# A change to a kernel

A Trainium2 kernel in Tile. Each change is traced through the code before it is run; then its result is given, and at the end why.

## The inputs

From the reference program:

~~~python
D_MODEL = 1024
BATCH = 1
SEQ = 128
DEPTH = 1
DEC_BATCH = 1
DEC_SEQ = 512
PAST_LEN = 128
GRID_W = 64
HEAD_DIM = 64
H_A = 8
H_B = 8
KV_B = 2
G_B = H_B // KV_B
W_A = H_A * HEAD_DIM
W_B = H_B * HEAD_DIM
KV_W_B = KV_B * HEAD_DIM
MIX_WIDTH = W_A + W_B
IN_WIDTH = 3 * W_A + W_B + 2 * KV_W_B
NA_ROWS = 8
NA_COLS = 16
SWA_WINDOW = 128
BLOCK = 128
D_FF = 2816
ROPE_THETA = 10000.0
EPS = 1e-6
NEG_INF = -1e30
kernel_name = 'hybrid_natten_swa_diffusion_step'
_first_inputs = setup_inputs
_narrow_inputs = setup_inputs
~~~

The reference program's inputs, by name, type and shape:

~~~text
x_prompt: float32 [1, 128, 1024]
x_sample: float32 [1, 512, 1024]
cache_a_k: float32 [1, 1, 128, 8, 64]
cache_a_v: float32 [1, 1, 128, 8, 64]
cache_b_k: float32 [1, 1, 128, 2, 64]
cache_b_v: float32 [1, 1, 128, 2, 64]
c: float32 [1, 1024]
c_ctx: float32 [1024]
w_mod: float32 [1, 1024, 6144]
b_mod: float32 [1, 6144]
g_mix_pre: float32 [1, 1024]
g_mix_post: float32 [1, 1024]
g_ffn_pre: float32 [1, 1024]
g_ffn_post: float32 [1, 1024]
w_in: float32 [1, 1024, 2304]
rpb_a: float32 [1, 8, 15, 31]
sink_b: float32 [1, 2, 4]
g_grp_a: float32 [1, 512]
g_grp_b: float32 [1, 512]
w_out: float32 [1, 1024, 1024]
w_up: float32 [1, 1024, 5632]
conv_w: float32 [1, 3, 5632]
conv_b: float32 [1, 5632]
w_down: float32 [1, 2816, 1024]
~~~

## The kernel

This version passes the check below. Parts that the changes do not touch are left out, as marked.

~~~python
from contextlib import ExitStack
import concourse.bass as bass
import concourse.tile as tile
from concourse import mybir
from concourse._compat import with_exitstack
from concourse.masks import make_identity
F32 = mybir.dt.float32
F32R = mybir.dt.float32r
ACTF = mybir.ActivationFunctionType
ALU = mybir.AluOpType
AX = mybir.AxisListType
D = 1024
KD = 8
T = 640
NP = 128
FF = 2816
NF = 22
EPS = 1e-6
NEG = -8e30
NU = 10
@with_exitstack
def trunk_kernel(
# ... lines 23 to 29 left out
):
    nc = tc.nc
    xp = x_prompt[0]
    xs = x_sample[0]
# ... lines 34 to 41 left out
    yp = y_prompt[0]
    ys = y_sample[0]
    wmod = w_mod[0]
    win = w_in[0]
    wout = w_out[0]
    wup = w_up[0]
    wdn = w_down[0]
    cp_ = ctx.enter_context(tc.tile_pool(name="const", bufs=1))
    up_ = ctx.enter_context(tc.tile_pool(name="u", bufs=NU))
    ws_ = ctx.enter_context(tc.tile_pool(name="ws", bufs=1))
    wr_ = ctx.enter_context(tc.tile_pool(name="wr", bufs=2))
    pp_ = ctx.enter_context(tc.tile_pool(name="p", bufs=6))
    fp_ = ctx.enter_context(tc.tile_pool(name="fp", bufs=2))
    qp_ = ctx.enter_context(tc.tile_pool(name="q", bufs=2))
    pt_ = ctx.enter_context(tc.tile_pool(name="pt", bufs=6))
    sm_ = ctx.enter_context(tc.tile_pool(name="sm", bufs=17))
    dr_ = ctx.enter_context(tc.tile_pool(name="dr", bufs=1, space=bass.MemoryType.DRAM))
    psg = ctx.enter_context(tc.tile_pool(name="psg", bufs=2, space=bass.MemoryType.PSUM))
    pss = ctx.enter_context(tc.tile_pool(name="pss", bufs=2, space=bass.MemoryType.PSUM))
    pst = ctx.enter_context(tc.tile_pool(name="pst", bufs=2, space=bass.MemoryType.PSUM))
    pso = ctx.enter_context(tc.tile_pool(name="pso", bufs=2, space=bass.MemoryType.PSUM))
    def const(shape, name, dt=F32):
        return cp_.tile(shape, dt, tag=name, name=name)
    def U(shape, name, dt=F32):
        return up_.tile(shape, dt, tag="u", name=name)
    wsn = [0]
    def WS(shape, name, i=None):
        if i is None:
            i = wsn[0] = 1 - wsn[0]
        return ws_.tile(shape, F32, tag=f"ws{i}", name=name)
    def PB(shape, name, dt=F32):
        return pp_.tile(shape, dt, tag="p", name=name)
    def FP(shape, name, dt=F32):
        return fp_.tile(shape, dt, tag="fp", name=name)
    def QT(shape, name, dt=F32):
        return qp_.tile(shape, dt, tag="q", name=name)
    def PT(shape, name, dt=F32):
        return pt_.tile(shape, dt, tag="pt", name=name)
    def SM(shape, name):
        return sm_.tile(shape, F32, tag="sm", name=name)
    PSB = {"g": psg, "s": pss, "t": pst, "o": pso}
    def PS(kind, name):
        return PSB[kind].tile([128, 512], F32, tag=kind, name=name)
    def f(ap):
        return ap.bitcast(F32)
    def act(out, in_, func=ACTF.Copy, **kw):
        return nc.scalar.activation(out=out, in_=in_, func=func, **kw)
    def tt(out, a, b, op, eng=None):
        return (eng or nc.vector).tensor_tensor(out=out, in0=a, in1=b, op=op)
    def ts(out, a, s1, s2, op0, op1=None, eng=None):
        e = eng or nc.vector
        if op1 is None:
            return e.tensor_scalar(out=out, in0=a, scalar1=s1, scalar2=None, op0=op0)
        return e.tensor_scalar(out=out, in0=a, scalar1=s1, scalar2=s2, op0=op0, op1=op1)
    def stt(out, a, s, b, op0, op1):
        return nc.vector.scalar_tensor_tensor(out=out, in0=a, scalar=s, in1=b, op0=op0, op1=op1)
    def split(hi, lo, src):
        act(hi, src)
        tt(lo, src, f(hi), ALU.subtract)
    def mm(out, l, r, start, stop, **kw):
        return nc.tensor.matmul(out, l, r, start=start, stop=stop, skip_group_check=True, **kw)
    def mm3(out, lh, ll, rh, rl, start, stop):
        mm(out, lh, rh, start, False)
        mm(out, lh, rl, False, False)
        mm(out, ll, rh, False, stop)
    ident = const([128, 128], "ident")
    sel = const([128, 2], "sel")
    T1 = const([128, 104], "T1")
    T2 = const([128, 176], "T2")
    cpad = const([128, KD, 32], "cpad")
    G1 = const([128, KD, 2], "G1")
    S1 = const([128, KD, 2], "S1")
    G2 = const([128, KD, 2], "G2")
    S2 = const([128, KD, 2], "S2")
    ones = const([128, 2], "ones")
    nhalf = const([128, 1], "nhalf")
    sink = const([128, 8], "sink")
    nsink = const([128, 8], "nsink")
    wmsk = const([128, 1152], "wmsk")
    rA = const([128, 5], "rA")
    rB = const([128, 5], "rB")
    ssA = const([128, 5], "ssA")
    ssB = const([128, 5], "ssB")
    W_MODT, W_C, W_CC, W_GM, W_GF, W_GA, W_GB, W_GMP, W_GFP = 0, 48, 56, 64, 72, 80, 84, 88, 96
    def rstd(ss, n, name):
        v = SM([128, 1], name + "v")
        ts(v, ss, 1.0 / n, EPS, ALU.mult, ALU.add, eng=nc.gpsimd)
        r = SM([128, 1], name + "r")
        tt(r, v, nhalf, ALU.pow, eng=nc.gpsimd)
        return r
    manual = ExitStack()
    manual.enter_context(tc.manual_schedule())
    make_identity(nc, ident)
    nc.vector.memset(ones, 1.0)
    nc.vector.memset(nhalf, -0.5)
    nc.vector.memset(ssA, 0.0)
    nc.vector.memset(ssB, 0.0)
    nc.vector.memset(cpad, 0.0)
    rp = FP([8, 15, 31], "rp")
    nc.scalar.dma_start(out=rp, in_=rpb_a[0])
    rows1 = FP([128, 128], "rows1")
    xp_ = [PT([128, 2, D], f"xs{t}") for t in range(3)]
    xt = [xp_[t // 2][:, t % 2, :] for t in range(5)]
    xsj = xs.rearrange("(r j c) d -> j r c d", r=8, j=8, c=8)
    for t in range(4):
        for jj in range(2):
            nc.sync.dma_start(out=xt[t][jj * 64:jj * 64 + 64, :], in_=xsj[2 * t + jj])
    nc.sync.dma_start(out=xt[4], in_=xp)
    for src, o, n in (
        (c_ctx.rearrange("(a b) -> a b", b=128), W_CC, 8),
        (c[0].rearrange("(a b) -> a b", b=128), W_C, 8),
        (b_mod[0].rearrange("(a b) -> a b", b=128), W_MODT, 48),
        (g_mix_pre[0].rearrange("(a b) -> a b", b=128), W_GM, 8),
        (g_ffn_pre[0].rearrange("(a b) -> a b", b=128), W_GF, 8),
        (g_grp_a[0].rearrange("(a b) -> a b", b=128), W_GA, 4),
        (g_mix_post[0].rearrange("(a b) -> a b", b=128), W_GMP, 8),
        (g_ffn_post[0].rearrange("(a b) -> a b", b=128), W_GFP, 8),
    ):
        nc.sync.dma_start(out=rows1[o:o + n, :], in_=src)
    for kv in range(2):
        nc.sync.dma_start(
# ... lines 163 to 168 left out
    PW = 48
# ... lines 170 to 173 left out
    def rev(ap, o, n):
        return bass.AP(tensor=ap.tensor, offset=ap.offset + 14 * 31 + o, ap=[list(ap.ap[0]), [-31, 15], [1, n]])
    ts(rpx[0][:, :, 15:31], rev(rp, 7, 16), 8.0, None, ALU.mult)
    ts(rpx[1][:, :, 8:39], rev(rp, 0, 31), 8.0, None, ALU.mult)
    scr = dr_.tile([2, 16, 120, PW], F32, name="scr")
    ftab = dr_.tile([2, 16, 120 * 32], F32, name="ftab")
    wm = {}
    vw = {}
    def load_wm(st):
        for i, o in enumerate((0, D)):
            t = U([128, KD, 256], f"wm{st}_{i}")
            nc.sync.dma_start(
                out=t, in_=wmod[:, o + st * 256:o + st * 256 + 256].rearrange("(k p) f -> p k f", p=128))
            wm[st, i] = t
    def load_vw(st):
        w = WS([128, 2, 512], "vw")
        nc.sync.dma_start(
            out=w, in_=win[st * 256:st * 256 + 256, 1024:1536].rearrange("(k p) f -> p k f", p=128))
        vw[st] = w
    def load_scr():
        for v in range(2):
            nc.sync.dma_start(
                out=scr[v].rearrange("q (h a) w -> h q (a w)", h=8),
                in_=rpx[v].rearrange("p a w -> p (a w)").unsqueeze(1).to_broadcast([8, 16, 720]),
            )
    def load_ftab():
        for v in range(2):
            sv = scr[v, 0]
            nc.sync.dma_start(
                out=ftab[v].rearrange("q (a k) -> q a k", k=32),
                in_=bass.AP(tensor=sv.tensor, offset=sv.offset + 15, ap=[[120 * PW - 1, 16], [PW, 120], [1, 32]]),
            )
    traw = {}
    def load_traw(h):
        traw[h] = t = PB([128, 2, 256], f"traw{h}")
        for v in range(2):
            for jj in range(2):
                fv = ftab[v]
                nc.sync.dma_start(
                    out=t[jj * 64:jj * 64 + 64, v, :],
                    in_=bass.AP(tensor=fv.tensor, offset=fv.offset + jj * 8 * 3840 + h * 480,
                                ap=[[32, 8], [3840, 8], [1, 256]]))
# ... lines 216 to 224 left out
    def x_norm(t):
        junk = wr_.tile([128, D], F32R, tag="wh", name="junk")
        ss = SM([128, 1], "ssx")
        act(junk, xt[t], ACTF.Square, accum_out=ss)
        r = rstd(ss, D, "rx")
        ts(xt[t], xt[t], r, None, ALU.mult)
    def x_trans(t):
        for kb in range(2):
            ps = PS("st"[kb], "pxs")
            for i in range(4):
                k = kb * 4 + i
                nc.tensor.transpose(ps[:, i * 128:i * 128 + 128], xt[t][:, k * 128:k * 128 + 128], ident)
            dst = xnT[kb][:, :, t * 128:t * 128 + 128]
            src = ps.rearrange("p (k t) -> p k t", k=4)
            if kb:
                nc.vector.tensor_copy(dst, src)
            else:
                act(dst, src)
    x_norm(0)
    x_norm(1)
    x_trans(0)
    x_norm(2)
    x_trans(1)
    ps = PS("o", "psr1")
    nc.tensor.transpose(ps[:, 0:104], rows1[0:104, :], ident[0:104, 0:104])
    nc.vector.tensor_copy(T1, ps[:, 0:104])
    x_norm(3)
    x_trans(2)
    x_norm(4)
    x_trans(3)
    for t_, o in ((0, W_CC), (1, W_C)):
        act(cpad[:, :, t_], T1[:, o:o + 8], ACTF.Silu)
    ts(nsink, sink, -1.0, None, ALU.mult, eng=nc.gpsimd)
    def ada_mm(ps_, chunks, c0, n):
        for k in range(KD):
            g = k % 4
            nc.tensor.matmul(
                ps_[32 * g:32 * g + 32, c0:c0 + n], cpad[:, k, :], chunks(k),
                start=(k < 4), stop=(k >= 4), tile_position=(0, 32 * g), skip_group_check=True,
            )
    def ada_sb(ps_):
        m = FP([128, 512], "m_sb")
        act(m, ps_)
        return m
    def ada_cols(m, lst, kind="g"):
        ps_ = PS(kind, "pscol")
        for i in range(4):
            nc.tensor.matmul(ps_[:, 2 * i:2 * i + 2], m[:, i * 128:i * 128 + 128], sel[:, 0:2], start=True, stop=True)
        for i0, n, Gt, St, k0, bcol, gcol in lst:
            pv = ps_[:, 2 * i0:2 * i0 + 2 * n].rearrange("p (k t) -> p k t", t=2)
# ... lines 275 to 285 left out
    hxH, hxL = hx[:, 0], hx[:, 1]
    def hh(k, lo, s):
        return (hL if lo else hH)[k // 4][:, k % 4, s]
    pv_ = [None] * 5
    vwt = {}
    VS = [slice(512, 640), None, slice(64, 192), slice(192, 320), slice(320, 448)]
    VO = (0, 2, 3, 4, 1)
    def ada1(st):
        ps = PS("o", "psada")
        for i in range(2):
            ada_mm(ps, lambda k, i=i: wm[st, i][:, k, :], 256 * i, 256)
        m = ada_sb(ps)
        ada_cols(m, [(0, 2, None, S1, 2 * st, 2 * st, 0), (2, 2, G1, None, 2 * st, 8 + 2 * st, W_GM)], "s")
    def vw_split(st):
        wh = wr_.tile([128, 2, 512], F32R, tag="wh", name="vwh")
        wl = wr_.tile([128, 2, 512], F32R, tag="wl", name="vwl")
        split(wh, wl, vw[st])
        vwt[st] = (wh, wl)
    def hidden(st):
        kb = st // 2
# ... lines 306 to 317 left out
    def va_mm(t, k):
        wh, wl = vwt[k // 2]
        l_ = (hxH[:, k, :], hxL[:, k, :]) if t == 1 else (hh(k, 0, VS[t]), hh(k, 1, VS[t]))
        mm3(pv_[t], l_[0], l_[1], wh[:, k % 2, :], wl[:, k % 2, :], k == 0, k == KD - 1)
    def va_k(k):
        if k == 0:
            for t, kd in zip(VO, "ggost"):
                pv_[t] = PS(kd, "psv")
        for t in VO:
            va_mm(t, k)
# ... lines 328 to 357 left out
        def perm(n, o, v, j0, nj, p0, p1):
            def run():
                b_ = traw[h][p0:p1, v, :]
                src = bass.AP(tensor=b_.tensor, offset=b_.offset + 7 * 32 + j0 * 8,
                              ap=[list(b_.ap[0]), [8, nj], [-32, 8], [1, 8]])
                dst = tb[p0:p1, o:o + nj * 64].rearrange("p (j r c) -> p j r c", r=8, c=8)
                e = perm_engs[n % len(perm_engs)]
                act(dst, src) if e is nc.scalar else e.tensor_copy(dst, src)
            return run
# ... lines 367 to 375 left out
    def wtile(src, f0):
        w = WS([128, KD, 128], "wst")
        nc.sync.dma_start(out=w, in_=src[:, f0:f0 + 128].rearrange("(k p) f -> p k f", p=128))
        wh = wr_.tile([128, KD, 128], F32R, tag="wh", name="wh")
        wl = wr_.tile([128, KD, 128], F32R, tag="wl", name="wl")
        split(wh, wl, w)
        return wh, wl
    class Stream:
        def __init__(self, srcs):
            self.srcs, self.w, self.s, self.nl, self.ns, self.nt = srcs, {}, {}, 0, 0, 0
        def load(self):
            if self.nl < len(self.srcs):
                w = self.w[self.nl] = WS([128, KD, 128], "wst", 0)
                for o, n, f0 in self.srcs[self.nl]:
                    nc.sync.dma_start(
                        out=w[:, :, o:o + n], in_=win[:, f0:f0 + n].rearrange("(k p) f -> p k f", p=128))
                self.nl += 1
        def split(self):
            if self.ns < len(self.srcs):
                wh = wr_.tile([128, KD, 128], F32R, tag="wh", name="wh")
                wl = wr_.tile([128, KD, 128], F32R, tag="wl", name="wl")
                split(wh, wl, self.w.pop(self.ns))
                self.s[self.ns] = (wh, wl)
                self.ns += 1
                self.load()
        def take(self):
            self.nt += 1
            return self.s.pop(self.nt - 1)
# ... lines 404 to 407 left out
    def splits(*parts):
        for h_, l_, s_ in parts:
            act(h_, s_)
        for h_, l_, s_ in parts:
            tt(l_, s_, f(h_), ALU.subtract)
    pend = []
    def flush():
        now, pend[:] = pend[:], []
        for fn in now:
            fn()
    def tgemm(w, ch):
        wh, wl = w
        ps_ = PS("g", "psg")
        s_ = slice(ch * 320, ch * 320 + 320)
        sd = side_gen(ps_[:, 320:450], m128)
# ... lines 423 to 432 left out
    RW = [slice(0, 64), slice(64, 128)]
    def scores(ps_, q, e, qs, kt, ks, W):
        r = RW[e]
        mm(ps_[:, 0:W], q[r, 0, qs], kt[r, 0, ks:ks + W], True, False)
        mm(ps_[:, 0:W], q[r, 0, qs], kt[r, 1, ks:ks + W], False, False)
        mm(ps_[:, 0:W], q[r, 1, qs], kt[r, 0, ks:ks + W], False, True)
    def k_ctx(kt, src, step, cnt):
        def dst(i):
            v = kt[:, i, :]
            return bass.AP(tensor=v.tensor, offset=v.offset, ap=[list(v.ap[0]), [step, cnt], [1, 128]])
        split(dst(0), dst(1), src.unsqueeze(1).to_broadcast([128, cnt, 128]))
    def prompt_k_out(kp, dst):
        pt = PS("t", "pst")
        nc.tensor.transpose(pt[:, 0:128], kp, ident)
        ko = FP([128, 128], "ko")
        nc.vector.tensor_copy(ko, pt[:, 0:128])
        nc.scalar.dma_start(out=dst, in_=ko)
    QK = {}
    def qk_gen(p):
# ... lines 452 to 463 left out
        QK[p] = (q, kt, vc)
        def part(o, src):
            n = src.shape[-1]
            return kt[:, 0, o:o + n], kt[:, 1, o:o + n], src
        w = stream.take()
        pt = PS("t", "pst")
# ... lines 470 to 475 left out
        def last():
            splits(part(704, ps3[:, 0:192]), part(1024, ps3[:, 192:320]))
            nc.vector.tensor_copy(cc[:, 2], ps3[:, 192:320])
            pend.append(lambda: prompt_k_out(cc[:, 2], nak[:, p * 128:p * 128 + 128]))
        pend.append(last)
    def soft1(ps_, W, tab, init):
        pb = PB([128, 512], "P")
        nm = SM([128, 1], "nm")
        nc.vector.tensor_tensor_reduce(
            out=pb[:, 0:W], in0=ps_[:, 0:W], in1=tab, scale=-0.125, scalar=init,
            op0=ALU.add, op1=ALU.min, accum_out=nm)
        sm = SM([128, 1], "smx")
        act(pb[:, 0:W], pb[:, 0:W], ACTF.Exp, scale=-1.0, bias=nm, accum_out=sm)
        return pb, nm, sm
    def soft2(pb, nm, sm, W, es, e):
        if es is not None:
            tt(sm, sm, es, ALU.add)
        rc = SM([128, 1], "rc")
        nc.vector.reciprocal(out=rc, in_=sm)
        ts(pb[:, 0:W], pb[:, 0:W], rc, None, ALU.mult, eng=nc.vector) if not e else act(pb[:, 0:W], pb[:, 0:W], scale=rc)
    def sink_exp(nm, hd):
        es = SM([128, 1], "es")
        act(es, sink[:, hd:hd + 1], ACTF.Exp, bias=nm)
        return es
    def pv_mm(ob, seq):
        c_, v, ph, pl = seq[0]
        mm(ob[:, c_], v, ph, True, False)
        for c2, v2, ph2, pl2 in seq[1:]:
            mm(ob[:, c2], v2, ph2, False, False)
            mm(ob[:, c2], v2, pl2, False, False)
        mm(ob[:, c_], v, pl, False, True)
    def o_sum(o, ob, e, N):
        s = RW[e]
        act(o[s, 0:N], ob[s])
        tt(o[s, 0:N], ob[RW[1 - e]], o[s, 0:N], ALU.add)
    def o_put(o, N, dH, dL, view, t0, ss):
        act(dH, view(o[:, 0:N]))
        tt(dL, view(o[:, 0:N]), f(dH), ALU.subtract)
        sqt = PB([128, 512], "sqt")
        act(jview(sqt) if view is jsrc else sqt[:, 0:N], view(o[:, 0:N]), ACTF.Square)
        nt = N // 128
        yield 0.22 * nt
        ps_ = PS("o", "psst")
        for t in range(nt):
            nc.tensor.matmul(ps_[:, 2 * t:2 * t + 2], sqt[:, t * 128:t * 128 + 128], ones, start=True, stop=True)
        yield 0.0
        tt(ss[:, t0:t0 + nt], ss[:, t0:t0 + nt], ps_[:, 0:2 * nt:2], ALU.add)
    KS = [(0, 320), (192, 384), (448, 384), (704, 320)]
    TS_ = [(576, 320), (320, 384), (192, 384), (0, 320)]
    TP = [(64, 192, 0), (0, 128, 256), (128, 256, 0), (0, 128, 192)]
    jview = lambda t: t.rearrange("p (r j c) -> p j r c", j=8, r=8)
    jsrc = lambda t: t.rearrange("p (j r c) -> p j r c", j=8, r=8)
    def natten_jobs(p):
# ... lines 529 to 557 left out
        def fin():
            vc = QK[p][2]
            o = PB([128, 512], "o32")
            for e in range(2):
                ob = PS("o", "psO")
                h = 2 * p + e
                V = lambda t: Vt[h // 4][:, t, h % 4, :, :].rearrange("p s d -> p (s d)")
                B = lambda a, b, n: tuple(x[:, a:b:n, :] for x in pts[e])
                pv_mm(ob, [
                    (slice(0, 512), vc[:, e, :, :].rearrange("p s d -> p (s d)"), *B(2, 12, 3)),
                    (slice(0, 256), V(2), *B(1, 4, 2)),
                    (slice(128, 384), V(3), *B(4, 7, 2)),
                    (slice(256, 512), V(4), *B(7, 10, 2)),
                    (slice(0, 128), V(1), *B(0, 1, 1)),
                    (slice(384, 512), V(1), *B(10, 11, 1)),
                ])
                yield 0.0 if e else 1.5
                o_sum(o, ob, e, 512)
            yield 0.0
            yield from o_put(o, 512, jview(oa[0][:, p, 128:640]), jview(oa[1][:, p, 128:640]), jsrc, 1, ssA)
        for i in range(4):
            for e in range(2):
                yield tile_job(i, e), (fin if (i, e) == (3, 1) else None)
    def prompt_job(qkt, ko, V, dst, ss, sk):
        t_ = []
        def job():
# ... lines 584 to 624 left out
        def fin():
            t = t_[0]
            ob = PS("o", "psO")
            for e in range(2):
                cs_ = slice(e * 128, e * 128 + 128)
                pv_mm(ob, [(cs_, V(e), t[:, 0, cs_], t[:, 1, cs_])])
            yield 0.0
            o = PB([128, 512], "o32")
            for e in range(2):
                o_sum(o, ob[:, e * 128:e * 128 + 128], e, 128)
            yield 0.0
            yield from o_put(o, 128, *dst(), lambda x: x, 0, ss)
        return job(), fin
    def stat(ss, dst):
        v = SM([128, 5], "stv")
        ts(v, ss, 1.0 / 512, EPS, ALU.mult, ALU.add, eng=nc.gpsimd)
        tt(dst, v, nhalf.to_broadcast([128, 5]), ALU.pow, eng=nc.gpsimd)
    m128 = T2[:, 0:128]
    sides = []
    def side_load(i=1):
        if sides and sides[0][1] is None:
            cb = sides[0][0]
            w = sides[0][1] = WS([128, KD, 128], "wms", i)
            nc.sync.dma_start(
                out=w, in_=wmod[:, cb * 128:cb * 128 + 128].rearrange("(k p) f -> p k f", p=128))
    def side_gen(ps_, m_, ahead=True):
        if not sides:
            return
        cb, w = sides.pop(0)
        what, k = cb // 8, cb % 8
        ada_mm(ps_, lambda k_: w[:, k_, :], 0, 128)
        yield 0.5
        act(m_, ps_[:, 0:128])
        if ahead:
            side_load()
        yield 0.0
        nc.tensor.matmul(ps_[:, 128:130], m_, sel[:, 0:2], start=True, stop=True, skip_group_check=True)
        yield 0.11
        bb = T1[:, cb:cb + 1].to_broadcast([128, 2])
        if what == 3:
            tt(S2[:, k, :], ps_[:, 128:130], bb, ALU.add)
        else:
            tmp = SM([128, 2], "gtmp")
            tt(tmp, ps_[:, 128:130], bb, ALU.add)
            if what == 4:
                ts(G2[:, k, :], tmp, 1.0, T1[:, W_GF + k:W_GF + k + 1], ALU.add, ALU.mult)
            else:
                gc = (W_GMP if what == 2 else W_GFP) + k
                ts((G1 if what == 2 else S1)[:, k, :], tmp, T1[:, gc:gc + 1], None, ALU.mult)
        yield 0.0
# ... lines 675 to 727 left out
    def vbt(t, kv):
        return (vb1 if t < 3 else vb2)[:, t % 3, kv, :]
    def put_vb(t, src):
        d = (vb1 if t < 3 else vb2)[:, t % 3, :, :].rearrange("p h (s d) -> p h s d", s=2)
        split(d[:, :, 0, :], d[:, :, 1, :], src.rearrange("p (h d) -> p h d", h=2))
    def rope(src, o, n, dH, dL):
        mask = [i ^ 16 for i in range(32)]
        rx = FP([128, 2, 320], "rx")
        x_, sh = rx[:, 0, 0:n], rx[:, 1, 0:n]
        tt(x_, src, cs[:, 0, o:o + n], ALU.mult)
        nc.vector.stream_shuffle(sh, src, mask)
        tt(sh, sh, cs[:, 1, o:o + n], ALU.mult)
        tt(x_, x_, sh, ALU.add)
        js = slice(o // 64, (o + n) // 64)
        split(jview(dH)[:, js], jview(dL)[:, js], x_.rearrange("p (j r c) -> p j r c", r=8, c=8))
# ... lines 743 to 760 left out
        pt = PS("t", "pstb")
        nc.tensor.transpose(pt[:, 0:128], ccb[:, 0], ident)
        def last():
            rope(p1[:, 0:192], 320, 192, dH, dL)
            split(kbt[:, 0, 768:896], kbt[:, 1, 768:896], p1[:, 192:320])
            nc.vector.tensor_copy(kbp, p1[:, 192:320])
            k_ctx(kbt, pt[:, 0:128], 640, 2)
            put_vb(5, ccb[:, 1])
            pend.append(lambda: prompt_k_out(kbp, nbk))
        pend.append(last)
    def vb_gen():
# ... lines 772 to 777 left out
        def a():
            act(vv[:, 5:8], p1[:, 0:192].rearrange("p (j r c) -> p j r c", j=3, r=8))
            act(vbT[:, 512:640], p1[:, 192:320])
            pend.append(b)
        def b():
            pt = PS("t", "pstb")
            for t in range(4):
                nc.tensor.transpose(pt[:, t * 128:t * 128 + 128], vbT[:, t * 128:t * 128 + 128], ident)
            pend.append(lambda: c_(pt))
        def c_(pt):
            for t in range(4):
                put_vb(1 + t, pt[:, t * 128:t * 128 + 128])
            pt2 = PS("t", "pstb")
            nc.tensor.transpose(pt2[:, 0:128], vbT[:, 512:640], ident)
            pend.append(lambda: d_(pt2))
        def d_(pt2):
            put_vb(0, pt2[:, 0:128])
            vbo = FP([128, 128], "vbo")
            nc.vector.tensor_copy(vbo, pt2[:, 0:128])
            nc.scalar.dma_start(out=nbv, in_=vbo)
        pend.append(a)
    QB = {}
    def qb_gen(g):
        q = QB[g] = QT([128, 2, T], f"qb{g}", F32R)
        w = stream.take()
        p0 = yield from tgemm(w, 0)
        dH, dL = q[:, 0, 0:512], q[:, 1, 0:512]
        pend.append(lambda: rope(p0[:, 0:320], 0, 320, dH, dL))
        p1 = yield from tgemm(w, 1)
        def last():
            rope(p1[:, 0:192], 320, 192, dH, dL)
            split(q[:, 0, 512:640], q[:, 1, 512:640], p1[:, 192:320])
        pend.append(last)
    KB = [(0, 384), (0, 512), (256, 512), (384, 384)]
    MO = [128, 512, 640, 0]
    TW = [(0, None, 1, 2), (0, 1, 2, 3), (3, 0, 1, 2), (2, 0, 1, None)]
    def window_jobs(g):
# ... lines 815 to 844 left out
        def fin():
            o = PB([128, 512], "o32")
            for kv in range(2):
                ob = PS("o", "psO")
                B = lambda a, b, n: tuple(x[:, a:b:n, :] for x in pts[kv])
                pv_mm(ob, [
                    (slice(0, 512), vbt(5, kv), *B(0, 16, 4)),
                    (slice(0, 256), vbt(1, kv), *B(2, 6, 3)),
                    (slice(0, 384), vbt(2, kv), *B(3, 10, 3)),
                    (slice(128, 512), vbt(3, kv), *B(7, 14, 3)),
                    (slice(256, 512), vbt(4, kv), *B(11, 15, 3)),
                ])
                yield 0.0 if kv else 1.7
                o_sum(o, ob, kv, 512)
            yield 0.0
            yield from o_put(o, 512, ob_[0][:, g, 128:640], ob_[1][:, g, 128:640], lambda x: x, 1, ssB)
# ... lines 861 to 863 left out
    def load_wo(grp, half, name):
        H = U([128, 4, 512], name + "H", F32R)
        L = U([128, 4, 512], name + "L", F32R)
# ... lines 867 to 883 left out
    Y = {}
    drained = []
    def wa_gen(half):
        H, L = load_wo(0, half, f"wa{half}")
# ... lines 888 to 905 left out
    def v_put(t):
        for i in range(2):
            src = pv_[t][:, i * 256:i * 256 + 256].rearrange("p (h d) -> p h d", d=64)
            split(Vt[i][:, t, :, 0, :], Vt[i][:, t, :, 1, :], src)
        if t == 0:
            vo = FP([128, 512], "vo")
            nc.vector.tensor_copy(vo, pv_[0])
            nc.scalar.dma_start(out=nav, in_=vo)
# ... lines 914 to 932 left out
    sides.extend([cb, None] for cb in list(range(24, 40)) + list(range(16, 24)))
    side_load()
    oa = [U([128, 4, T], f"oa{i}", F32R) for i in range(2)]
    ob_ = []
    def pre_natten(p):
        def run():
            fill_run(1e9)
            flush()
            if p < 3:
                fill.append((f"qk{p + 1}", qk_gen(p + 1)))
                for h in (2 * p + 2, 2 * p + 3):
                    bg.append(lambda h=h: load_traw(h))
                    bg.extend(tab_ops(h, (nc.gpsimd,)))
            else:
                fill.append(("kb", kb_gen()))
                fill.append(("vb", vb_gen()))
                fill.append(("qb0", qb_gen(0)))
        return run
    def pre_window(g):
        def run():
            fill_run(1e9)
            for _ in range(4 if g == 0 else 1):
                flush()
            if g == 0:
                ob_.extend(U([128, 4, T], f"ob{i}", F32R) for i in range(2))
            if g < 3:
                fill.append((f"qb{g + 1}", qb_gen(g + 1)))
            else:
                fill.append(("wa0", wa_gen(0)))
        return run
    slots = []
# ... lines 964 to 984 left out
    for sl in slots:
# ... lines 986 to 993 left out
    stat(ssB, rB)
    def load_gate(cols, name):
        gt = PT([128, 2, D], name)
        for t_ in range(2):
            for half in range(2):
                ps_ = PS("s", "psgt")
                for i in range(4):
                    nc.tensor.transpose(
                        ps_[:, i * 128:i * 128 + 128],
                        cols[:, half * 4 + i, t_:t_ + 1].to_broadcast([128, 128]), ident)
                o_ = gt[:, t_, half * 512:half * 512 + 512]
                if half:
                    act(o_, ps_)
                else:
                    nc.vector.tensor_copy(o_, ps_)
        return gt[:, 0], gt[:, 1]
    gg1 = load_gate(G1, "gga")
    wb = [load_wo(1, half, f"wb{half}") for half in range(2)]
    h2H = [U([128, 4, 644], f"h2H{i}", F32R) for i in range(2)]
    h2L = [U([128, 4, 644], f"h2L{i}", F32R) for i in range(2)]
    for h_ in h2H + h2L:
        for o, n in ((0, 1), (129, 2), (643, 1)):
            nc.vector.memset(f(h_[:, :, o:o + n]), 0.0)
    TO = [1, 131, 259, 387, 515]
    for t in range(5):
        sl = slice(t * 128, t * 128 + 128)
        ss2 = SM([128, 2], "ssy")
        for half in range(2):
            H, L = wb[half]
            ps_ = PS("g", "psyb")
            for k in range(4):
                mm3(ps_, ob_[0][:, k, sl], ob_[1][:, k, sl], H[:, k, :], L[:, k, :], k == 0, k == 3)
            yh = Y[t][:, half * 512:half * 512 + 512]
            stt(yh, ps_, rB[:, t:t + 1], yh, ALU.mult, ALU.add)
            jk = PB([128, 512], "jk")
            act(jk, yh, ACTF.Square, accum_out=ss2[:, half:half + 1])
        xr = WS([128, D], "xr")
        nc.scalar.dma_start(out=xr, in_=(xp if t == 0 else xs[(t - 1) * 128:t * 128, :]))
        ss = SM([128, 1], "ssyt")
        tt(ss, ss2[:, 0:1], ss2[:, 1:2], ALU.add, eng=nc.gpsimd)
        r = rstd(ss, D, "ry")
        stt(Y[t], Y[t], r, gg1[0 if t == 0 else 1], ALU.mult, ALU.mult)
        tt(Y[t], Y[t], xr, ALU.add)
        xn = PT([128, D], "xn")
        ssx = SM([128, 1], "ssx1")
        act(xn, Y[t], ACTF.Square, accum_out=ssx)
        r = rstd(ssx, D, "rx1")
        ts(xn, Y[t], r, None, ALU.mult)
        ty = 0 if t == 0 else 1
        for kb in range(2):
            pt = PS("t", "psh2")
            hf = PB([128, 512], "h2f")
            for kk in range(4):
                k = kb * 4 + kk
                nc.tensor.transpose(pt[:, kk * 128:kk * 128 + 128], xn[:, k * 128:k * 128 + 128], ident)
            for kk in range(4):
                k = kb * 4 + kk
                ks = slice(kk * 128, kk * 128 + 128)
                if kk % 2:
                    ts(hf[:, ks], pt[:, ks], G2[:, k, ty:ty + 1], S2[:, k, ty:ty + 1], ALU.mult, ALU.add)
                else:
                    act(hf[:, ks], pt[:, ks], ACTF.Identity, scale=G2[:, k, ty:ty + 1], bias=S2[:, k, ty:ty + 1])
            hv = hf.rearrange("p (k t) -> p k t", k=4)
            split(h2H[kb][:, :, TO[t]:TO[t] + 128], h2L[kb][:, :, TO[t]:TO[t] + 128], hv)
    for i in range(2):
        rows = PB([128, 128], "rows2")
        srcs = (conv_w[0, 0], conv_w[0, 1]) if i == 0 else (conv_w[0, 2], conv_b[0])
        for j in range(2):
            nc.scalar.dma_start(out=rows[j * 44:j * 44 + 44, :], in_=srcs[j].rearrange("(a b) -> a b", b=128))
        ps = PS("s", "psr2")
        nc.tensor.transpose(ps[:, 0:88], rows[0:88, :], ident[0:88, 0:88])
        nc.vector.tensor_copy(T2[:, i * 88:i * 88 + 88], ps[:, 0:88])
    CH = [(0, 322), (320, 324)]
    aT = []
    sides.extend([cb, None] for cb in range(40, 48))
    sd = iter(())
    for fi in range(NF):
        if fi == 6:
            gg2 = load_gate(S1, "ggb")
        if fi % 4 == 0:
            aT.append(U([128, 4, 642], f"aT{fi // 4}"))
        cv = []
        for gv in range(2):
            fo = gv * NF + fi
            wh, wl = wtile(wup, fo * 128)
            if gv == 0:
                cvp = PT([128, 2, 642], "cv")
            cvt = cvp[:, gv]
            w0, w1, w2, cb = (T2[:, i * 44 + fo:i * 44 + fo + 1] for i in range(4))
            for ch in range(2):
                c0, n = CH[ch]
                ps_ = PS("gsto"[(2 * fi + gv) % 4], "psu")
                if ch == 1 and sides:
                    side_load(None)
                    sd = side_gen(ps_[:, 324:454], PB([128, 128], "m2"), False)
                for k in range(KD):
                    if ch == 1 and k in (0, 3):
                        next(sd, None)
                    mm3(ps_[:, 0:n], wh[:, k, :], wl[:, k, :], h2H[k // 4][:, k % 4, c0:c0 + n],
                        h2L[k // 4][:, k % 4, c0:c0 + n], k == 0, k == KD - 1)
                if ch == 1:
                    next(sd, None)
                    next(sd, None)
                o_ = cvt[:, c0:c0 + n - 2]
                act(o_, ps_[:, 1:n - 1], ACTF.Identity, scale=w1, bias=cb)
                stt(o_, ps_[:, 0:n - 2], w0, o_, ALU.mult, ALU.add)
                stt(o_, ps_[:, 2:n], w2, o_, ALU.mult, ALU.add)
            cv.append(cvt)
        act(cv[0], cv[0], ACTF.Silu)
        tt(aT[fi // 4][:, fi % 4, :], cv[0], cv[1], ALU.mult)
    AO = [0, 130, 258, 386, 514]
    y0t = [PT([128, 4, 512], f"y0{i}") for i in range(2)]
    y0 = [y0t[t // 4][:, t % 4, :] for t in range(5)]
    kinds = [["g", "g", "s", "s", "t"], ["t", "o", "o", "g", "g"]]
    ssdc = const([128, 10], "ssdc")
    ssd = [[ssdc[:, half * 5 + t:half * 5 + t + 1] for t in range(5)] for half in range(2)]
    for half in range(2):
        fs = slice(half * 512, half * 512 + 512)
        pd = [PS(kinds[half][t], f"psd{half}{t}") for t in range(5)]
        ah = {}
        def down(t, wk, f0, j):
            aH, aL = ah[f0 // 4]
            i = f0 % 4
            sl = slice(AO[t], AO[t] + 128)
            mm3(pd[t], aH[:, i, sl], aL[:, i, sl], wk[0][:, j, :], wk[1][:, j, :], f0 == 0, f0 == NF - 1)
        def fin(t):
            if half == 0:
                nc.vector.tensor_copy(y0[t], pd[t])
                jk = PB([128, 512], "jk2")
                act(jk, pd[t], ACTF.Square, accum_out=ssd[0][t])
                return
            jk = PB([128, 512], "jk2")
            act(jk, pd[t], ACTF.Square, accum_out=ssd[1][t])
            ss = SM([128, 1], "ssdt")
            tt(ss, ssd[0][t], ssd[1][t], ALU.add, eng=nc.gpsimd)
            r = rstd(ss, D, "rd")
            g_ = gg2[0 if t == 0 else 1]
            stt(y0[t], y0[t], r, g_[:, 0:512], ALU.mult, ALU.mult)
            tt(Y[t][:, 0:512], y0[t], Y[t][:, 0:512], ALU.add)
            yb = PB([128, 512], "yb")
            stt(yb, pd[t], r, g_[:, 512:1024], ALU.mult, ALU.mult)
            tt(Y[t][:, 512:1024], yb, Y[t][:, 512:1024], ALU.add)
            nc.sync.dma_start(out=(yp if t == 0 else ys[(t - 1) * 128:t * 128, :]), in_=Y[t])
        wk = []
        for kk in range(11):
            w = WS([128, 2, 512], "wd")
            nc.sync.dma_start(
                out=w, in_=wdn[kk * 256:kk * 256 + 256, fs].rearrange("(k p) f -> p k f", p=128))
            wh = wr_.tile([128, 2, 512], F32R, tag="wh", name="wdh")
            wl = wr_.tile([128, 2, 512], F32R, tag="wl", name="wdl")
            split(wh, wl, w)
            wk.append((wh, wl))
            u, i2 = kk // 2, 2 * (kk % 2)
            if i2 == 0:
                ah[u] = (U([128, 4, 642], "aH", F32R), U([128, 4, 642], "aL", F32R))
            split(ah[u][0][:, i2:i2 + 2, :], ah[u][1][:, i2:i2 + 2, :], aT[u][:, i2:i2 + 2, :])
            if kk < 9:
                for j in range(2):
                    for t in range(5):
                        down(t, wk[kk], 2 * kk + j, j)
        for t in range(5):
            for kk in (9, 10):
                for j in range(2):
                    down(t, wk[kk], 2 * kk + j, j)
            fin(t)
def _consts():
# ... lines 1160 to 1177 left out
    L = np.where(k >= q, 0.0, NEG).astype(np.float32)
    H = np.where(k <= q, 0.0, NEG).astype(np.float32)
    Z = np.zeros((128, 128), np.float32)
# ... lines 1181 to 1187 left out
_INS = ['x_prompt', 'x_sample', 'cache_a_k', 'cache_a_v', 'cache_b_k', 'cache_b_v', 'c', 'c_ctx', 'w_mod', 'b_mod',
        'g_mix_pre', 'g_mix_post', 'g_ffn_pre', 'g_ffn_post', 'w_in', 'rpb_a', 'sink_b', 'g_grp_a', 'g_grp_b',
        'w_out', 'w_up', 'conv_w', 'conv_b', 'w_down']
_CONST = ['rope_cs', 'wmask_c', 'sel_c']
_OUTS = [((1, 128, 1024), 'float32'), ((1, 512, 1024), 'float32'), ((1, 1, 128, 8, 64), 'float32'),
         ((1, 1, 128, 8, 64), 'float32'), ((1, 1, 128, 2, 64), 'float32'), ((1, 1, 128, 2, 64), 'float32')]
def kernel(**inputs):
# ... lines 1195 to 1202 left out
    for name in _INS + _CONST:
        a = _np.ascontiguousarray(consts[name] if name in consts else inputs[name])
        arrays[f"in_{name}_dram"] = a
        args.append(nc.dram_tensor(f"in_{name}_dram", a.shape, _mybir.dt.from_np(a.dtype), kind="ExternalInput").ap())
    for i, (shape, dtype) in enumerate(_OUTS):
        dt = _mybir.dt.from_np(_np.dtype(dtype))
        args.append(nc.dram_tensor(f"out_{i}_dram", shape, dt, kind="ExternalOutput").ap())
# ... lines 1210 to 1214 left out
~~~

## The check

Each version is built for the chip and then run in the instruction-level simulator with its race detector on. The run must end, and the outputs must be finite and agree with the reference within bounds. A version can fail by a data race, a semaphore race, a deadlock, NaN or inf, wrong values, a read of memory that it has not written, or a refusal by the build. The simulator fills memory that was never written with NaN and refuses most reads of bytes that still belong to an earlier tile. Tile gives a tile its slot at its first write; tiles of one tag take their slots in the order in which the code first writes them, while other ready work may be reordered; a deadlock over slots is found when the kernel is built. The race detector takes semaphore waits and drains, with what follows from them, as order. Queue order serves between TensorE's matmuls and transposes, except in the row-tile case below; on another engine it does not order a compute instruction's write after an earlier compute instruction's read, whatever the distance. It also counts as data races, when nothing orders them, two engines on one PSUM bank and 32-partition quadrant, reads included; two matmuls from different row tiles of one tiling mode into one bank and quadrant; and two Pool instructions in which different Q7 cores both read or both write the same 16 partitions, the cores being counted from each operand's start partition. A wait on an engine's compute instruction covers its earlier compute instructions. Most reads of SBUF or PSUM bytes last written under another tensor's name are refused, padding included.

## Change 1, to the kernel above

~~~diff
--- before.py
+++ after.py
@@ -113,8 +113,8 @@
     S1 = const([128, KD, 2], "S1")
     G2 = const([128, KD, 2], "G2")
     S2 = const([128, KD, 2], "S2")
-    ones = const([128, 2], "ones")
-    nhalf = const([128, 1], "nhalf")
+    cst = const([128, 4], "cst")
+    ones, nhalf, zero = cst[:, 0:2], cst[:, 2:3], cst[:, 3:4]
     sink = const([128, 8], "sink")
     nsink = const([128, 8], "nsink")
     wmsk = const([128, 1152], "wmsk")
@@ -135,6 +135,7 @@
     nc.vector.memset(ones, 1.0)
     nc.vector.memset(nhalf, -0.5)
     nc.vector.memset(ssA, 0.0)
+    nc.vector.memset(zero, 0.0)
     nc.vector.memset(ssB, 0.0)
     nc.vector.memset(cpad, 0.0)
     rp = FP([8, 15, 31], "rp")
@@ -248,6 +249,8 @@
     ps = PS("o", "psr1")
     nc.tensor.transpose(ps[:, 0:104], rows1[0:104, :], ident[0:104, 0:104])
     nc.vector.tensor_copy(T1, ps[:, 0:104])
+    for o, n in ((W_GF, 8), (W_GMP, 16)):
+        ts(T1[:, o:o + n], T1[:, o:o + n], D ** 0.5, None, ALU.mult, eng=nc.gpsimd)
     x_norm(3)
     x_trans(2)
     x_norm(4)
@@ -1015,92 +1018,254 @@
         for o, n in ((0, 1), (129, 2), (643, 1)):
             nc.vector.memset(f(h_[:, :, o:o + n]), 0.0)
     TO = [1, 131, 259, 387, 515]
-    for t in range(5):
-        sl = slice(t * 128, t * 128 + 128)
-        ss2 = SM([128, 2], "ssy")
-        for half in range(2):
-            H, L = wb[half]
-            ps_ = PS("g", "psyb")
-            for k in range(4):
-                mm3(ps_, ob_[0][:, k, sl], ob_[1][:, k, sl], H[:, k, :], L[:, k, :], k == 0, k == 3)
-            yh = Y[t][:, half * 512:half * 512 + 512]
-            stt(yh, ps_, rB[:, t:t + 1], yh, ALU.mult, ALU.add)
-            jk = PB([128, 512], "jk")
-            act(jk, yh, ACTF.Square, accum_out=ss2[:, half:half + 1])
-        xr = WS([128, D], "xr")
-        nc.scalar.dma_start(out=xr, in_=(xp if t == 0 else xs[(t - 1) * 128:t * 128, :]))
-        ss = SM([128, 1], "ssyt")
-        tt(ss, ss2[:, 0:1], ss2[:, 1:2], ALU.add, eng=nc.gpsimd)
-        r = rstd(ss, D, "ry")
-        stt(Y[t], Y[t], r, gg1[0 if t == 0 else 1], ALU.mult, ALU.mult)
-        tt(Y[t], Y[t], xr, ALU.add)
-        xn = PT([128, D], "xn")
-        ssx = SM([128, 1], "ssx1")
-        act(xn, Y[t], ACTF.Square, accum_out=ssx)
-        r = rstd(ssx, D, "rx1")
-        ts(xn, Y[t], r, None, ALU.mult)
-        ty = 0 if t == 0 else 1
-        for kb in range(2):
-            pt = PS("t", "psh2")
-            hf = PB([128, 512], "h2f")
-            for kk in range(4):
-                k = kb * 4 + kk
-                nc.tensor.transpose(pt[:, kk * 128:kk * 128 + 128], xn[:, k * 128:k * 128 + 128], ident)
-            for kk in range(4):
-                k = kb * 4 + kk
-                ks = slice(kk * 128, kk * 128 + 128)
-                if kk % 2:
-                    ts(hf[:, ks], pt[:, ks], G2[:, k, ty:ty + 1], S2[:, k, ty:ty + 1], ALU.mult, ALU.add)
-                else:
-                    act(hf[:, ks], pt[:, ks], ACTF.Identity, scale=G2[:, k, ty:ty + 1], bias=S2[:, k, ty:ty + 1])
-            hv = hf.rearrange("p (k t) -> p k t", k=4)
-            split(h2H[kb][:, :, TO[t]:TO[t] + 128], h2L[kb][:, :, TO[t]:TO[t] + 128], hv)
     for i in range(2):
         rows = PB([128, 128], "rows2")
         srcs = (conv_w[0, 0], conv_w[0, 1]) if i == 0 else (conv_w[0, 2], conv_b[0])
         for j in range(2):
-            nc.scalar.dma_start(out=rows[j * 44:j * 44 + 44, :], in_=srcs[j].rearrange("(a b) -> a b", b=128))
+            nc.sync.dma_start(out=rows[j * 44:j * 44 + 44, :], in_=srcs[j].rearrange("(a b) -> a b", b=128))
         ps = PS("s", "psr2")
         nc.tensor.transpose(ps[:, 0:88], rows[0:88, :], ident[0:88, 0:88])
         nc.vector.tensor_copy(T2[:, i * 88:i * 88 + 88], ps[:, 0:88])
+    xrp = [PT([128, 2, D], "xr") for _ in range(2)] + [None]
+    xr = {}
+    def load_x(t):
+        if xrp[t // 2] is None:
+            xrp[t // 2] = PT([128, 2, D], "xr")
+        xr[t] = xrp[t // 2][:, t % 2, :]
+        nc.sync.dma_start(out=xr[t], in_=(xp if t == 0 else xs[(t - 1) * 128:t * 128, :]))
+    def rsq(a, b, name):
+        v = SM([128, 1], name + "v")
+        ts(v, a, b, D * EPS, ALU.add, ALU.add, eng=nc.gpsimd)
+        r = SM([128, 1], name + "r")
+        tt(r, v, nhalf, ALU.pow, eng=nc.gpsimd)
+        return r
+    ss2, xns = {}, {}
+    HV = [slice(0, 512), slice(512, 1024)]
+    pj = {}
+    def p_mm(t, half):
+        sl = slice(t * 128, t * 128 + 128)
+        H, L = wb[half]
+        ps_ = pj[t, half] = PS("gso"[(2 * t + half) % 3], "psyb")
+        for k in range(4):
+            mm3(ps_, ob_[0][:, k, sl], ob_[1][:, k, sl], H[:, k, :], L[:, k, :], k == 0, k == 3)
+    def p_y(t, half):
+        if half == 0:
+            ss2[t] = SM([128, 2], "ssy")
+        yh = Y[t][:, HV[half]]
+        stt(yh, pj.pop((t, half)), rB[:, t:t + 1], yh, ALU.mult, ALU.add)
+    def p_sq(t, half):
+        jk = PB([128, 512], "jk")
+        act(jk, Y[t][:, HV[half]], ACTF.Square, accum_out=ss2[t][:, half:half + 1])
+    def p_z(t, half):
+        yh = Y[t][:, HV[half]]
+        tt(yh, yh, gg1[0 if t == 0 else 1][:, HV[half]], ALU.mult, eng=(nc.vector if half else nc.gpsimd))
+    def p_r(t):
+        ry[t] = rsq(ss2[t][:, 0:1], ss2[t][:, 1:2], "ry")
+    def p_x(t):
+        stt(Y[t], Y[t], ry[t], xr[t], ALU.mult, ALU.add)
+    def p_sx(t):
+        xns[t] = QT([128, D], "xn")
+        act(xns[t], Y[t], ACTF.Square, accum_out=ss2[t][:, 0:1])
+        ry[t] = rsq(ss2[t][:, 0:1], zero, "rx1")
+    def p_n(t):
+        ts(xns[t], Y[t], ry[t], None, ALU.mult)
+    hfs = {}
+    ry = {}
+    def p_T(t):
+        for kb in range(2):
+            pt = PS("t", "psh2")
+            hfs[t, kb] = pt, PB([128, 512], "h2f")
+            for kk in range(4):
+                k = kb * 4 + kk
+                nc.tensor.transpose(pt[:, kk * 128:kk * 128 + 128], xns[t][:, k * 128:k * 128 + 128], ident)
+    def p_h(t, kb, kks, dve=False):
+        pt, hf = hfs[t, kb]
+        ty = 0 if t == 0 else 1
+        for kk in kks:
+            k = kb * 4 + kk
+            ks = slice(kk * 128, kk * 128 + 128)
+            if dve:
+                ts(hf[:, ks], pt[:, ks], G2[:, k, ty:ty + 1], S2[:, k, ty:ty + 1], ALU.mult, ALU.add)
+            else:
+                act(hf[:, ks], pt[:, ks], ACTF.Identity, scale=G2[:, k, ty:ty + 1], bias=S2[:, k, ty:ty + 1])
+    def p_s(t, kb, lo):
+        hv = hfs[t, kb][1].rearrange("p (k t) -> p k t", k=4)
+        h_, l_ = (x[kb][:, :, TO[t]:TO[t] + 128] for x in (h2H, h2L))
+        if lo:
+            tt(l_, hv, f(h_), ALU.subtract)
+        else:
+            act(h_, hv)
+    def p_hl1(t):
+        p_h(t, 1, (0, 1))
+        p_s(t, 1, 0)
+    wu = {}
+    wraw = {}
+    def up_w(fi, gv, early=False, part=0):
+        f0 = (gv * NF + fi) * 128
+        if early and part == 0:
+            w = WS([128, KD, 128], "wst")
+            nc.sync.dma_start(out=w, in_=wup[:, f0:f0 + 128].rearrange("(k p) f -> p k f", p=128))
+            u = U([128, 2, KD, 128], "wu", F32R)
+            wu[fi, gv] = u[:, 0], u[:, 1]
+            act(u[:, 0], w)
+            wraw[fi, gv] = w
+        elif early:
+            h_, l_ = wu[fi, gv]
+            tt(l_, wraw.pop((fi, gv)), f(h_), ALU.subtract)
+        else:
+            wu[fi, gv] = wtile(wup, f0)
     CH = [(0, 322), (320, 324)]
     aT = []
-    sides.extend([cb, None] for cb in range(40, 48))
+    cvs = {}
+    up = {}
     sd = iter(())
-    for fi in range(NF):
-        if fi == 6:
-            gg2 = load_gate(S1, "ggb")
+    def up_mm(fi, gv, ch):
+        nonlocal sd
+        wh, wl = wu[fi, gv]
+        if fi not in cvs:
+            cvs[fi] = PT([128, 2, 642], "cv")
+        c0, n = CH[ch]
+        ps_ = up[fi, gv, ch] = PS("gsot"[(2 * fi + gv) % 4], "psu")
+        side = ch == 1 and fi > 1
+        if side and sides:
+            side_load(None)
+            sd = side_gen(ps_[:, 324:454], PB([128, 128], "m2"), False)
+        for k in range(KD):
+            if side and k in (0, 3):
+                next(sd, None)
+            mm3(ps_[:, 0:n], wh[:, k, :], wl[:, k, :], h2H[k // 4][:, k % 4, c0:c0 + n],
+                h2L[k // 4][:, k % 4, c0:c0 + n], k == 0, k == KD - 1)
+        if side:
+            next(sd, None)
+            next(sd, None)
+    def up_ev(fi, gv, ch):
+        fo = gv * NF + fi
+        w0, w1, w2, cb = (T2[:, i * 44 + fo:i * 44 + fo + 1] for i in range(4))
+        c0, n = CH[ch]
+        ps_ = up.pop((fi, gv, ch))
+        o_ = cvs[fi][:, gv, c0:c0 + n - 2]
+        act(o_, ps_[:, 1:n - 1], ACTF.Identity, scale=w1, bias=cb)
+        stt(o_, ps_[:, 0:n - 2], w0, o_, ALU.mult, ALU.add)
+        stt(o_, ps_[:, 2:n], w2, o_, ALU.mult, ALU.add)
+    def up_ch(fi, gv, ch):
+        up_mm(fi, gv, ch)
+        up_ev(fi, gv, ch)
+    def up_act(fi):
         if fi % 4 == 0:
             aT.append(U([128, 4, 642], f"aT{fi // 4}"))
-        cv = []
+        cv = cvs[fi]
+        act(cv[:, 0], cv[:, 0], ACTF.Silu)
+        tt(aT[fi // 4][:, fi % 4, :], cv[:, 0], cv[:, 1], ALU.mult)
+    for t in range(4):
+        load_x(t)
+    for gv in range(2):
+        up_w(0, gv)
+    manual = ExitStack()
+    manual.enter_context(tc.manual_schedule())
+    sides.extend([cb, None] for cb in range(40, 48))
+    act_sides = []
+    def side_next():
+        for x in sides:
+            if x[1] is None:
+                x[1] = WS([128, KD, 128], "wms")
+                nc.sync.dma_start(
+                    out=x[1], in_=wmod[:, x[0] * 128:x[0] * 128 + 128].rearrange("(k p) f -> p k f", p=128))
+                return
+    tn = [0]
+    def tick():
+        tn[0] += 1
+        for g_ in list(act_sides):
+            if next(g_, None) is None:
+                act_sides.remove(g_)
+        if sides and len(act_sides) < 2 and tn[0] > 8:
+            g_ = side_gen(PS("gso"[len(sides) % 3], "psada"), PB([128, 128], "m2"), False)
+            act_sides.append(g_)
+            next(g_)
+            side_next()
+    side_next()
+    side_next()
+    p_mm(0, 0)
+    p_y(0, 0)
+    p_sq(0, 0)
+    p_z(0, 0)
+    for t in range(5):
+        p_mm(t, 1)
+        tick()
+        p_y(t, 1)
+        if t == 4:
+            p_s(2, 1, 1)
+        p_sq(t, 1)
+        p_z(t, 1)
+        p_r(t)
+        if t > 0:
+            p_n(t - 1)
+        if True and 1 < t < 4:
+            p_hl1(t - 2)
+        p_x(t)
+        tick()
+        if True and 1 < t < 4:
+            p_s(t - 2, 1, 1)
+        if t < 4:
+            p_mm(t + 1, 0)
+            p_y(t + 1, 0)
+            if t > 0:
+                p_T(t - 1)
+        else:
+            up_mm(0, 0, 0)
+            p_T(3)
+        tick()
+        if t > 0:
+            p_h(t - 1, 0, range(4))
+            p_h(t - 1, 1, (2, 3), True)
+            p_s(t - 1, 0, 0)
+            p_s(t - 1, 0, 1)
+            if t >= 3 or not True:
+                p_hl1(t - 1)
+                if t != 3:
+                    p_s(t - 1, 1, 1)
+        if t < 4:
+            p_sq(t + 1, 0)
+        p_sx(t)
+        tick()
+        if t < 4:
+            p_z(t + 1, 0)
+        if t == 2:
+            load_x(4)
+    up_mm(0, 1, 0)
+    up_w(1, 0, True, 0)
+    p_n(4)
+    up_w(1, 0, True, 1)
+    tick()
+    p_T(4)
+    up_mm(1, 0, 0)
+    up_ev(0, 0, 0)
+    p_h(4, 0, range(4))
+    p_h(4, 1, (2, 3), True)
+    p_s(4, 0, 0)
+    p_s(4, 0, 1)
+    p_hl1(4)
+    p_s(4, 1, 1)
+    up_w(1, 1, True, 0)
+    up_w(1, 1, True, 1)
+    up_ev(0, 1, 0)
+    up_mm(1, 1, 0)
+    up_ev(1, 0, 0)
+    up_ev(1, 1, 0)
+    while act_sides:
+        tick()
+    manual.close()
+    for fi in range(2):
         for gv in range(2):
-            fo = gv * NF + fi
-            wh, wl = wtile(wup, fo * 128)
-            if gv == 0:
-                cvp = PT([128, 2, 642], "cv")
-            cvt = cvp[:, gv]
-            w0, w1, w2, cb = (T2[:, i * 44 + fo:i * 44 + fo + 1] for i in range(4))
+            up_ch(fi, gv, 1)
+        up_act(fi)
+    for fi in range(2, NF):
+        if fi == 8:
+            gg2 = load_gate(S1, "ggb")
+        for gv in range(2):
+            up_w(fi, gv)
             for ch in range(2):
-                c0, n = CH[ch]
-                ps_ = PS("gsto"[(2 * fi + gv) % 4], "psu")
-                if ch == 1 and sides:
-                    side_load(None)
-                    sd = side_gen(ps_[:, 324:454], PB([128, 128], "m2"), False)
-                for k in range(KD):
-                    if ch == 1 and k in (0, 3):
-                        next(sd, None)
-                    mm3(ps_[:, 0:n], wh[:, k, :], wl[:, k, :], h2H[k // 4][:, k % 4, c0:c0 + n],
-                        h2L[k // 4][:, k % 4, c0:c0 + n], k == 0, k == KD - 1)
-                if ch == 1:
-                    next(sd, None)
-                    next(sd, None)
-                o_ = cvt[:, c0:c0 + n - 2]
-                act(o_, ps_[:, 1:n - 1], ACTF.Identity, scale=w1, bias=cb)
-                stt(o_, ps_[:, 0:n - 2], w0, o_, ALU.mult, ALU.add)
-                stt(o_, ps_[:, 2:n], w2, o_, ALU.mult, ALU.add)
-            cv.append(cvt)
-        act(cv[0], cv[0], ACTF.Silu)
-        tt(aT[fi // 4][:, fi % 4, :], cv[0], cv[1], ALU.mult)
+                up_ch(fi, gv, ch)
+        up_act(fi)
     AO = [0, 130, 258, 386, 514]
     y0t = [PT([128, 4, 512], f"y0{i}") for i in range(2)]
     y0 = [y0t[t // 4][:, t % 4, :] for t in range(5)]
@@ -1117,23 +1282,19 @@
             sl = slice(AO[t], AO[t] + 128)
             mm3(pd[t], aH[:, i, sl], aL[:, i, sl], wk[0][:, j, :], wk[1][:, j, :], f0 == 0, f0 == NF - 1)
         def fin(t):
+            g_ = gg2[0 if t == 0 else 1][:, fs]
+            jk = PB([128, 512], "jk2")
+            act(jk, pd[t], ACTF.Square, accum_out=ssd[half][t])
             if half == 0:
-                nc.vector.tensor_copy(y0[t], pd[t])
-                jk = PB([128, 512], "jk2")
-                act(jk, pd[t], ACTF.Square, accum_out=ssd[0][t])
+                tt(y0[t], pd[t], g_, ALU.mult)
                 return
-            jk = PB([128, 512], "jk2")
-            act(jk, pd[t], ACTF.Square, accum_out=ssd[1][t])
-            ss = SM([128, 1], "ssdt")
-            tt(ss, ssd[0][t], ssd[1][t], ALU.add, eng=nc.gpsimd)
-            r = rstd(ss, D, "rd")
-            g_ = gg2[0 if t == 0 else 1]
-            stt(y0[t], y0[t], r, g_[:, 0:512], ALU.mult, ALU.mult)
-            tt(Y[t][:, 0:512], y0[t], Y[t][:, 0:512], ALU.add)
+            r = rsq(ssd[0][t], ssd[1][t], "rd")
             yb = PB([128, 512], "yb")
-            stt(yb, pd[t], r, g_[:, 512:1024], ALU.mult, ALU.mult)
-            tt(Y[t][:, 512:1024], yb, Y[t][:, 512:1024], ALU.add)
-            nc.sync.dma_start(out=(yp if t == 0 else ys[(t - 1) * 128:t * 128, :]), in_=Y[t])
+            tt(yb, pd[t], g_, ALU.mult)
+            dst = yp if t == 0 else ys[(t - 1) * 128:t * 128, :]
+            for h_, y_ in enumerate((y0[t], yb)):
+                stt(Y[t][:, HV[h_]], y_, r, Y[t][:, HV[h_]], ALU.mult, ALU.add)
+                nc.sync.dma_start(out=dst[:, HV[h_]], in_=Y[t][:, HV[h_]])
         wk = []
         for kk in range(11):
             w = WS([128, 2, 512], "wd")
~~~

### Trace

1. Hunks in order.
   - `ones`, `nhalf` and `zero` become columns of a const tile `cst` [128,4]; a memset of `zero` is added.
   - Columns 72:80 and 88:104 of `T1` are scaled by 32 on Pool.
   - The projection loop becomes `p_*` stages. `xn` moves to tag `q`, `xr` to tag `pt`, and PSUM goes over tags g, s, o, t.
   - `wu` tiles come from tag `u`, and the sides 40..47 run from `tick` with weights in `ws0`/`ws1`. The section lies in a second `tc.manual_schedule()`.
   - The FFN loop is split into `up_mm`/`up_ev`/`up_act`, with `fi` 0 and 1 partly inside the manual section.
   - `fin(t)` folds the gain in first, uses `rsq`, and stores each half by its own DMA.

2. Constants. Columns 0:2, 2:3 and 3:4 of `cst` are each written by a Vector memset before any reader. `nhalf.to_broadcast` is applied to a slice, as `T1[:, cb:cb+1].to_broadcast` already is. This closes.

3. Arithmetic. `rsq` gives (ss + D·EPS)^-0.5, which is the old r divided by 32. `W_GF` feeds G2, `W_GMP` feeds G1, `W_GFP` feeds S1: exactly the scaled columns 72:80 and 88:104. `W_GM` at 64:72 stays with `rstd`. S2 is an unscaled shift. `p_sq` reads Y before `p_z` multiplies the gain in. Values agree.

4. Does `accum_out=ss2[t][:, 0:1]` in `p_sx` add to the old sum? The removed code passed a fresh, never-set `SM` tile as `accum_out`, so the output is replaced. `p_r` reads the old value earlier in the code, and the overlap is tracked by Tile. Closed.

5. Tag `q`, 2 slots: `xns[t]` is first written in `p_sx(t)` and last read in `p_T(t)`, one trip later, ahead of `p_sx(t+1)`. At most two are alive. Size is 4096 B against 5120 B for a [128,2,640] tile.

6. Tag `pt`, 6 slots. `gg1` and two `xr` pairs are live. The third pair is loaded at the end of t = 2, when pair 0 has had its last read in `p_x(1)`. `cvs[0]` is first written in `up_ev(0,0,0)`, after pair 1, `gg1` and pair 2 have their last reads. Where Y lies is left out; even with three more tiles of this tag the count stays at six.

7. Tag `u`: before the section 2 `ob_`, 4 `wb`, 4 `h2`, ten in all. `wu[1,0]` is first written after `p_mm(4,1)`, so `wb` and `ob_` are finished. Closed.

8. Tags `ws0`/`ws1`, one slot each. `WS` with no index flips the tag at each call. `side_next` and `up_w` both use this form, so from the first `side_next` on the tags strictly alternate. Call the side weights A..H (cb 40..47) and the tags x, y: A=x, B=y, C=x, ... G=x, H=y. Two are loaded before the loop; each started side loads one more. After six starts all eight are loaded, with G and H unread in both slots.

9. How many sides are started before `up_w(1, 0, True, 0)`? Each trip of t calls `tick()` four times, so ticks 1..4 belong to t=0, 9..12 to t=2, 17..20 to t=4. Starts need `tn[0] > 8` and fewer than two active. A generator yields four times: start 0.5, then 0.0, 0.11, 0.0, and ends at its fifth `next`.
   - Tick 9 starts A, tick 10 starts B.
   - A ends at 13, so C starts at 13; B ends at 14, so D starts at 14.
   - C ends at 17, E starts; D ends at 18, F starts and `side_next` loads H.
   - Ticks 19 and 20 have E and F active and start nothing.
   - The yielded 0.0 is not None, so `is None` does not cut a generator short.
   
   So G and H hold both ws slots when the loop ends.

10. After the loop: `up_w(1, 0, True, 0)` asks for tag x, held by G. G's reader is `ada_mm` in the side started at tick 21, the single `tick()` before `p_T(4)`. The weight DMA waits for that matmul; `act(u[:, 0], w)` waits for the DMA. Does that matmul depend on the stalled ACT work? Its PSUM is `"gso"[2 % 3]`, tag o. Earlier o tiles are D's, last read at tick 17, and `p_mm(4,0)`'s, read in `p_y(4,0)`. Neither lies behind the stalled activation. With each engine in written order this first wait can resolve, though a slot is requested ahead of its release in the text.

11. The second one: `up_w(1, 1, True, 0)` asks for tag y, held by H. Tick 21 ended E and started G, so F and G were active and H could not start. F ends only at tick 22, and that tick is in `while act_sides: tick()`. The written order after `p_T(4)` is:
    - `up_w(1, 1, True, 0)`: DMA into y, then `act(u[:, 0], w)`;
    - `up_w(1, 1, True, 1)`: `tt(l_, ...)` from the same raw tile;
    - `up_mm(1, 1, 0)`: TensorE reads `wu[1, 1]`;
    - then `tick()` 22: TensorE `ada_mm` reads H.

12. Is this a cycle? The DMA into y needs H released, hence `ada_mm(H)` done. `up_mm(1,1,0)` needs `wu[1,1]`, hence that DMA. On TensorE `ada_mm(H)` is written after `up_mm(1,1,0)`, and the section is under `tc.manual_schedule()`, which keeps the written order. The Trainium skill's TensorE page states that matmuls start and complete in program order, only weight loads being pulled ahead, so the array will not step around it. Also `ada_mm(H)` cannot slip earlier by itself: `act_sides` holds two entries until tick 22. The cycle closes.

13. Could the parity differ, so that `up_w(1,1)` lands on another tag? Both tags are held by G and H whatever the starting value of `wsn`; the two `up_w` calls take one each. With alternation `up_w(1,1)` takes H's; the other parity cannot arise. Leftovers in `sides` from the earlier phase would only add unread weights.

14. Remaining places. In `fin`, ACT and Vector both read `pd[t]`; Tile orders same-bank pairs within a tensor. `dst[:, HV[h_]]` halves are disjoint. The side PSUM tags find a finished tile at each start: E's s tile is last read at tick 20, before `up_mm(0,1,0)` takes an s slot. These close.

15. Weighing. Step 12's slot cycle holds regardless of timing, since it rests on tick counts and written order; step 10's early request is a milder form of the same thing. No race or wrong value was found that would come before. The forecast is a deadlock over the `ws` slots, expected to be found while building.

Verdict before the run: it deadlocks (chance of passing: 6 in 100).

### Result

The version deadlocked.

~~~text
DeadlockException: Deadlock detected!
Tile wst_5017 (needed by I-5018, InstDMACopy from kernel.py::1107) is waiting for a slot of tag 'ws0' of pool 'ws' (bufs=1); all of that tag's slots are held by wms_4856.
Tile psu_5136 (needed by I-5137, InstMatmult from kernel.py::102) is waiting for a slot of tag 'o' of pool 'pso' (bufs=2); all of that tag's slots are held by psada_4954, psu_4977.
Tile wst_5448 (needed by I-5449, InstDMACopy from kernel.py::381) is waiting for a slot of tag 'ws1' of pool 'ws' (bufs=1); all of that tag's slots are held by wst_5321.
If the tiles on a line above must be live at the same time, raise bufs= for their tag or give some of them another tag.
  line 1371, in kernel: with _tile.TileContext(nc) as tc:
~~~

## Trying a fix

Steps 11 to 13 found it: wst_5017, from `up_w(1, 1, True, 0)`, wants ws0, and wms_4856 is H, unread until tick 22. psu_5136 waits behind this on G's psada_4954 and psu_4977 of `up_mm(1, 0, 0)`; wst_5448 likewise follows. Step 10's early request is mended too.

~~~diff
--- before.py
+++ after.py
@@ -1233,8 +1233,8 @@
             load_x(4)
     up_mm(0, 1, 0)
+    tick()
     up_w(1, 0, True, 0)
     p_n(4)
     up_w(1, 0, True, 1)
-    tick()
     p_T(4)
     up_mm(1, 0, 0)
@@ -1246,4 +1246,5 @@
     p_hl1(4)
     p_s(4, 1, 1)
+    tick()
     up_w(1, 1, True, 0)
     up_w(1, 1, True, 1)
~~~

Tick 21 now starts G before its slot is requested, and tick 22 ends F and starts H before `up_w(1, 1, True, 0)`. H's s tile can follow E's, last read at tick 20, and G's and H's `m2` tiles find finished p slots. The final loop still drains both sides by tick 26. The slot cycle should be gone; the remaining risk is a fault in the left-out lines or in the later section that the deadlock hid. Chance of passing: 83 in 100.

The patched version passed the check.

The run confirms that the two moved or added ticks build and pass together; neither ran alone, and the patched version was not run on a chip. The patch cures the cycle. The first edit mends no proven fault: the failing build had already met that request. What changes otherwise is the written order: the side stages of tick 21 now precede both parts of `up_w(1, 0)` and `p_n(4)`, and those of tick 22 now precede `up_w(1, 1)`, `up_mm(1, 1, 0)` and three `up_ev` calls. Loading H only where its side starts is another possible cure, which was not tried.

## Why change 1 failed

Inside a `manual_schedule` that orders every engine, as here, a slot's last reader must be written before any work on that reader's own engine that needs the next tile of the slot, and it must not itself wait for work that another engine has queued behind that tile. The rule comes from the code and the message. Before the change, in the FFN loop, `side_load(None)` directly preceded the `side_gen` that read the weight, so no later load could be written between a side weight and its reader.

On a chip. The build stops while the instructions are being ordered, so no program exists and nothing reaches a chip.

The trace in hindsight. Steps 11 and 12 decided it, on the tick count of step 9, and all three hold.

The result settles step 10's doubt: `ws1` had already passed on to `wst_5321`, by its number likely `up_w(3, 0)`, so the first early request was met. The run of the patched version bears out step 12's reliance on written order: with H's reader written ahead of the second early load, the build completes. Where Y lies in step 6, and possible leftovers in `sides` in step 13, rested on left-out lines. No second fault appeared behind the first.

To carry over. When prefetched weights and other loads share single-slot tags inside a hand-ordered section, count the ticks to find which prefetched tile is still unread at each new load, and check that its last reader is written before any same-engine work that needs that load. Check also, as step 10 does, that the reader waits for nothing queued behind that load on another engine.
